# A change to a kernel

A Trainium2 kernel in Tile. Each change is traced through the code before it is run; then its result is given, and at the end why.

## The inputs

From the reference program:

~~~python
D_MODEL = 2048
BATCH = 1
SEQ = 256
DEPTH = 2
CHUNK = 64
EXPAND = 2
D_INNER = EXPAND * D_MODEL
HEAD_DIM = 128
N_HEADS = D_INNER // HEAD_DIM
N_LEFT_CHUNKS = 8
BAND = (N_LEFT_CHUNKS + 1) * CHUNK
REL_CLIP = 256
N_REL = 2 * REL_CLIP + 1
Q_BLOCK = 128
N_A_LAYERS = DEPTH // 2
N_B_LAYERS = DEPTH - N_A_LAYERS
EPS = 1e-6
NEG_INF = -1e30
kernel_name = "yoco_chunked_relbias_forgetting_attn"
_drawn_inputs = setup_inputs
def setup_inputs(seed: int = 0) -> dict:
    key = jax.random.key(seed)
    ks = jax.random.split(key, 16)
    f32 = jnp.float32
    d_scale = D_MODEL ** -0.5
    out_scale = 0.5 * D_INNER ** -0.5
    x = jax.random.normal(ks[0], (BATCH, SEQ, D_MODEL), f32)
    a_norm = 1.0 + 0.02 * jax.random.normal(ks[1], (N_A_LAYERS, D_MODEL), f32)
    a_w_in = d_scale * jax.random.normal(ks[2], (N_A_LAYERS, D_MODEL, 4 * D_INNER), f32)
    a_rel_bias = 0.1 * jax.random.normal(ks[3], (N_A_LAYERS, N_HEADS, N_REL), f32)
    a_w_out = out_scale * jax.random.normal(ks[4], (N_A_LAYERS, D_INNER, D_MODEL), f32)
    kv_norm = 1.0 + 0.02 * jax.random.normal(ks[5], (D_MODEL,), f32)
    kv_w = d_scale * jax.random.normal(ks[6], (D_MODEL, 2 * D_INNER), f32)
    f_w = d_scale * jax.random.normal(ks[7], (D_MODEL, N_HEADS), f32)
    f_b = jnp.linspace(1.0, 5.0, N_HEADS, dtype=f32) + 0.1 * jax.random.normal(ks[8], (N_HEADS,), f32)
    b_norm = 1.0 + 0.02 * jax.random.normal(ks[9], (N_B_LAYERS, D_MODEL), f32)
    b_w_in = d_scale * jax.random.normal(ks[10], (N_B_LAYERS, D_MODEL, 2 * D_INNER), f32)
    b_w_out = out_scale * jax.random.normal(ks[11], (N_B_LAYERS, D_INNER, D_MODEL), f32)
    final_norm = 1.0 + 0.02 * jax.random.normal(ks[12], (D_MODEL,), f32)
    return {"x": x, "a_norm": a_norm, "a_w_in": a_w_in, "a_rel_bias": a_rel_bias,
            "a_w_out": a_w_out, "kv_norm": kv_norm, "kv_w": kv_w, "f_w": f_w,
            "f_b": f_b, "b_norm": b_norm, "b_w_in": b_w_in, "b_w_out": b_w_out,
            "final_norm": final_norm}
def setup_inputs(seed=0):
    import zlib
    import numpy as np
    out = dict(_drawn_inputs(seed))
    spreads = {}
    factors = {'a_norm': 8.0,
     'a_rel_bias': 8.0,
     'kv_norm': 8.0,
     'f_w': 2.932,
     'b_norm': 8.0,
     'final_norm': 2.903}
    for name, (base, spread) in spreads.items():
        noise = np.random.default_rng([zlib.crc32(name.encode()), seed]).standard_normal(out[name].shape)
        drawn = base * np.exp(spread * noise) if base else spread * noise
        out[name] = __import__('jax').numpy.asarray(drawn.astype(out[name].dtype))
    for name, factor in factors.items():
        out[name] = (out[name] * factor).astype(out[name].dtype)
    return out
~~~

## The kernel

This version passes the check below.

~~~python
import numpy as np
from contextlib import ExitStack
import concourse.bass as bass
import concourse.tile as tile
from concourse import mybir
from concourse.masks import make_identity
from concourse._compat import with_exitstack
F32 = mybir.dt.float32
F32R = mybir.dt.float32r
AF = mybir.ActivationFunctionType
OP = mybir.AluOpType
AX = mybir.AxisListType
P = 128
S = 256
NT = S // P
D = 2048
DI = 4096
H = 32
DH = 128
CHUNK = 64
REL = 256
NREL = 2 * REL + 1
EPS = 1e-6
NEG = -1e30
SCALE = DH ** -0.5
KD = D // P
KI = DI // P
HG = 2
NG = H // HG
GC = HG * DH
UN = 512
KB = 2
SQ = 32
RAW = 5
DEPTH = 2
LATE = 8
KEPT = 5
BIG = 8
TERMS = 8
QK_STEPS = {0: 1, 1: 1, 2: 1, 3: 1, 4: 1, 5: 1, 6: 1, 7: 1}
PV_STEPS = {0: 2, 1: 2, 2: 1, 3: 1, 5: 1, 6: 1, 7: 1}
B1_STEPS = {0: 1, 1: 1, 2: 1, 3: 1, 4: 1, 5: 1, 6: 1, 7: 1}
B2_STEPS = {0: 2, 1: 1, 3: 1, 4: 1, 5: 1, 6: 1}
BO_STEPS = {i: 1 for i in range(16)}
def r32(ap):
    return ap.bitcast(F32)
@with_exitstack
def trunk(ctx, tc, x, a_norm, a_w_in, a_rel, a_w_out, kv_norm, kv_w, f_w, f_b,
          b_norm, b_w_in, b_w_out, final_norm, out):
    nc = tc.nc
    pe, act, dve, pool, sp = nc.tensor, nc.scalar, nc.vector, nc.gpsimd, nc.sync
    const = ctx.enter_context(tc.tile_pool(name="const", bufs=1))
    big = ctx.enter_context(tc.tile_pool(name="big", bufs=16))
    stream = ctx.enter_context(tc.tile_pool(name="stream", bufs=3))
    att = ctx.enter_context(tc.tile_pool(name="att", bufs=1))
    small = ctx.enter_context(tc.tile_pool(name="small", bufs=2))
    ps_acc = ctx.enter_context(tc.tile_pool(name="ps_acc", bufs=4, space=bass.MemoryType.PSUM))
    ps_at = ctx.enter_context(tc.tile_pool(name="ps_at", bufs=4, space=bass.MemoryType.PSUM))
    dram = ctx.enter_context(tc.tile_pool(name="dram", bufs=1, space=bass.MemoryType.DRAM))
    def bank(name):
        return ps_at.tile([P, 512], F32, name=name, tag="at")
    def big_tile(shape, dt, name):
        return big.tile(shape, dt, name=name, tag="big")
    xf = x.rearrange("b (t p) d -> p (b t) d", p=P)
    of = out.rearrange("b (t p) d -> p (b t) d", p=P)
    ident = const.tile([P, P], F32, name="ident")
    make_identity(nc, ident)
    gain = const.tile([P, 3 * KD], F32, name="gain")
    warm = const.tile([P, 1], F32, name="warm")
    pool.memset(warm, 0.0)
    act.activation(warm, warm, AF.Exp)
    def load_gains(norms, k0, eng):
        n = len(norms) * KD
        grow = small.tile([2 * KD, P], F32, name=f"grow{k0}", tag="grow", bufs=1)
        for i, g in enumerate(norms):
            eng.dma_start(out=grow[i * KD:(i + 1) * KD, :], in_=g.rearrange("(k p) -> k p", p=P))
        ps = bank(f"gain_ps{k0}")
        pe.transpose(ps[:, :n], grow[:n], ident[:n, :n])
        dve.tensor_copy(gain[:, k0:k0 + n], ps[:, :n])
    load_gains([a_norm], 0, act)
    GA, GKV, GB = 0, KD, 2 * KD
    triu = const.tile([P, P], F32, name="triu")
    pool.memset(triu, 1.0)
    pool.affine_select(out=triu, in_=triu, compare_op=OP.is_ge, fill=0.0, base=0,
                       pattern=[[1, P]], channel_multiplier=-1)
    ones = const.tile([P, P], F32, name="ones")
    pool.memset(ones, 1.0)
    def rstd_of(ssq, name, n=NT):
        v = small.tile([P, n], F32, name=f"v_{name}", tag="rs_v")
        dve.tensor_scalar(v, ssq, 1.0 / D, EPS, op0=OP.mult, op1=OP.add)
        sd = small.tile([P, n], F32, name=f"sd_{name}", tag="rs_sd")
        act.activation(sd, v, AF.Sqrt)
        y = small.tile([P, n], F32, name=f"y_{name}", tag="rs_y")
        dve.reciprocal(y, sd)
        r = const.tile([P, n], F32, name=f"rstd_{name}")
        e = small.tile([P, n], F32, name=f"e_{name}", tag="rs_e")
        dve.tensor_mul(e, y, y)
        dve.tensor_mul(e, e, v)
        dve.tensor_scalar(e, e, -0.5, 1.5, op0=OP.mult, op1=OP.add)
        dve.tensor_mul(r, y, e)
        if n < NT:
            return r, None
        hr = const.tile([P, n], F32, name=f"half_{name}")
        dve.tensor_scalar(hr, r, 0.5, None, op0=OP.mult)
        return r, hr
    class Stat:
        def __init__(self, name, n):
            self.hi = [big_tile([P, BIG, S], F32R, name=f"{name}h{i}") for i in range(n // BIG)]
            self.lo = [big_tile([P, BIG, S], F32R, name=f"{name}l{i}") for i in range(n // BIG)]
        def h(self, k):
            return self.hi[k // BIG][:, k % BIG, :]
        def l(self, k):
            return self.lo[k // BIG][:, k % BIG, :]
    def split_x(dst, src_ps, k, g0):
        hi, lo = dst.h(k), dst.l(k)
        gk = gain[:, g0 + k:g0 + k + 1]
        act.activation(hi, src_ps, AF.Copy, scale=gk)
        dve.scalar_tensor_tensor(lo, src_ps, gk, r32(hi), op0=OP.mult, op1=OP.subtract)
    def x_to_T(src, k0, outs):
        for c in range(0, 4, 2):
            ps = bank(f"xT_{k0 + c}")
            for i in range(2):
                for t in range(NT):
                    pe.transpose(ps[:, i * S + t * P:i * S + (t + 1) * P],
                                 src[t][:, (c + i) * P:(c + i + 1) * P], ident)
            for i in range(2):
                for dst, g0 in outs:
                    split_x(dst, ps[:, i * S:(i + 1) * S], k0 + c + i, g0)
    def mm3(acc, lhs, k, t, hi, lo, nk):
        ts = slice(t * P, (t + 1) * P)
        pe.matmul(acc[t], lhs.h(k)[:, ts], hi, start=k == 0, stop=False)
        pe.matmul(acc[t], lhs.h(k)[:, ts], lo, start=False, stop=False)
        pe.matmul(acc[t], lhs.l(k)[:, ts], hi, start=False, stop=k == nk - 1)
    class Feed:
        def __init__(self, specs):
            self.todo = ((spec, b) for spec in specs for b in range(spec["nk"] // KB))
            self.ready = []
            self.loads = []
        def load(self):
            for spec, b in self.todo:
                raw = stream.tile([P, KB, UN], F32, name=f"{spec['name']}_raw{b}", tag="raw", bufs=RAW)
                width = UN // len(spec["segs"])
                wr = spec["w"].rearrange("(k p) c -> p k c", p=P)
                for i, c in enumerate(spec["segs"]):
                    sp.dma_start(out=raw[:, :, i * width:(i + 1) * width],
                                 in_=wr[:, b * KB:(b + 1) * KB, c:c + width])
                self.loads.append((spec, b, raw))
                return
        def prepare(self):
            self.load()
            if not self.loads:
                return
            spec, b, raw = self.loads.pop(0)
            nm, h = spec["name"], b - (spec["nk"] // KB - spec["late"])
            if 0 <= h < spec["kept"]:
                both = big_tile([P, 2, KB, UN], F32R, f"{nm}_keep{b}")
                hi, lo = both[:, 0], both[:, 1]
            else:
                hi = stream.tile([P, KB, UN], F32R, name=f"{nm}_hi{b}", tag="hi")
                lo = stream.tile([P, KB, UN], F32R, name=f"{nm}_lo{b}", tag="lo")
            act.activation(hi, raw, AF.Copy)
            self.split = dve.tensor_sub(lo, raw, r32(hi))
            self.ready.append((hi, lo))
        def get(self):
            while len(self.ready) <= DEPTH:
                n = len(self.ready)
                self.prepare()
                if len(self.ready) == n:
                    break
            return self.ready.pop(0)
    def spec(name, w, segs, nk, late=0, kept=0):
        return dict(name=name, w=w, segs=segs, nk=nk, late=late, kept=kept)
    specs = []
    for g in range(NG):
        specs.append(spec(f"aqk{g}", a_w_in, [g * GC, DI + g * GC], KD))
        specs.append(spec(f"avg{g}", a_w_in, [2 * DI + g * GC, 3 * DI + g * GC], KD))
    for u in range(4):
        specs.append(spec(f"ao{u}", a_w_out, [u * UN], KI))
    for g in range(NG):
        specs.append(spec(f"bkv{g}", kv_w, [g * GC, DI + g * GC], KD))
        specs.append(spec(f"bqg{g}", b_w_in, [g * GC, DI + g * GC], KD))
    for u in range(4):
        last = u == 3
        specs.append(spec(f"bo{u}", b_w_out, [u * UN], KI, LATE if last else 0, KEPT if last else 0))
    feed = Feed(specs)
    order = iter(specs)
    def unit(lhs):
        sp_ = next(order)
        nk, nb = sp_["nk"], sp_["nk"] // KB
        acc = [ps_acc.tile([P, UN], F32, name=f"{sp_['name']}_acc{t}", tag="acc") for t in range(NT)]
        held = []
        for b in range(nb):
            hi, lo = feed.get()
            hold = b >= nb - sp_["late"]
            if hold:
                held.append((b, hi, lo))
            for j in range(KB):
                for t in range(1 if hold else NT):
                    mm3(acc, lhs, b * KB + j, t, hi[:, j], lo[:, j], nk)
            yield acc
        for b, hi, lo in held:
            for j in range(KB):
                mm3(acc, lhs, b * KB + j, 1, hi[:, j], lo[:, j], nk)
    def flip(dst, src, i):
        for j in range(P // SQ):
            dve.transpose(dst[j * SQ:(j + 1) * SQ, ..., i * SQ:(i + 1) * SQ],
                          src[i * SQ:(i + 1) * SQ, ..., j * SQ:(j + 1) * SQ])
    def evac_scaled(acc, c0, c1, rs, dst):
        for t in range(NT):
            act.activation(dst[:, t], acc[t][:, c0:c1], AF.Copy, scale=rs[:, t:t + 1])
    def split(src, tag):
        hi = att.tile(list(src.shape), F32R, name=f"{tag}h", tag=f"{tag}h")
        act.activation(hi, src, AF.Copy)
        lo = att.tile(list(src.shape), F32R, name=f"{tag}l", tag=f"{tag}l")
        dve.tensor_sub(lo, src, r32(hi))
        return hi, lo
    def dot3(out_, a, b, stop=True):
        pe.matmul(out_, a[0], b[0], start=True, stop=False)
        pe.matmul(out_, a[0], b[1], start=False, stop=False)
        pe.matmul(out_, a[1], b[0], start=False, stop=stop)
    def attention(g, bias1, bias0, qkT, vg, half, ocat):
        kh, kl = split(qkT[:, HG:], "wide")
        qh, ql = split(qkT[:, :HG, P:], "q1")
        yield
        s1p = bank("s1p")[:, :].rearrange("p (i s) -> p i s", i=HG)
        s0p = bank("s0p")[:, :HG * P].rearrange("p (i s) -> p i s", i=HG)
        for i in range(HG):
            dot3(s1p[:, i], (qh[:, i], ql[:, i]), (kh[:, i], kl[:, i]))
        for i in range(HG):
            pe.matmul(s0p[:, i], qkT[:, i, :P], qkT[:, HG + i, :P], start=True, stop=True)
        s = att.tile([P, HG, 1 + NT, P], F32, name="s", tag="s")
        sv = s.rearrange("p i c k -> p i (c k)")
        nm = small.tile([P, NT, HG], F32, name="nm")
        sm = small.tile([P, NT, HG], F32, name="sm")
        for t, sp_, s_, bias in ((1, s1p, sv[:, :, P:], bias1), (0, s0p, sv[:, :, :P], bias0)):
            dve.scalar_tensor_tensor(s_, sp_, SCALE, bias, op0=OP.mult, op1=OP.add)
            dve.tensor_reduce(nm[:, t], s_, axis=AX.X, op=OP.max, negate=True)
            for i in range(HG):
                act.activation(s_[:, i], s_[:, i], AF.Exp, bias=nm[:, t, i:i + 1],
                               accum_out=sm[:, t, i:i + 1])
            yield
        pT = att.tile([P, HG, 1 + NT, P], F32, name="pT")
        for b in range(P // SQ):
            flip(pT, s, b)
            yield
        ph, pl = split(pT[:, :, :NT].rearrange("p i c q -> p i (c q)"), "wide")
        c = small.tile([P, NT, HG], F32, name="csc")
        dve.reciprocal(c, sm)
        dve.tensor_mul(c, c, half[:, :, None].to_broadcast([P, NT, HG]))
        (vh, vl, v1), gs = vg()
        op = bank("op").rearrange("p (i s) -> p i s", i=HG)
        for i in range(HG):
            cols = slice(i * DH, (i + 1) * DH)
            dot3(op[:, i], (vh[:, cols], vl[:, cols]), (ph[:, i], pl[:, i]), False)
            pe.matmul(op[:, i, P:], v1[:, cols], pT[:, i, NT], start=False, stop=True)
        for t in range(NT):
            for i in range(HG):
                cols = slice(i * DH, (i + 1) * DH)
                act.activation(gs[:, t, cols], gs[:, t, cols], AF.Copy, scale=c[:, t, i:i + 1])
        yield
        gT = att.tile([P, HG, NT, P], F32, name="gT", tag="s")
        gsv, gTv = gs.rearrange("p t (i d) -> p t i d", d=DH), gT.rearrange("p i t q -> p t i q")
        for b in range(P // SQ):
            flip(gTv, gsv, b)
            if b % 2:
                yield
        oT = att.tile([P, HG, S], F32, name="oT", tag="pT")
        dve.tensor_mul(oT, op, gT.rearrange("p i t q -> p i (t q)"))
        h0 = g * HG
        hi = ocat.hi[h0 // BIG][:, h0 % BIG:h0 % BIG + HG, :]
        lo = ocat.lo[h0 // BIG][:, h0 % BIG:h0 % BIG + HG, :]
        act.activation(hi, oT, AF.Copy)
        dve.tensor_sub(lo, oT, r32(hi))
        yield
    def v_split(acc, c0, rs):
        hi = att.tile([P, GC], F32R, name="vh")
        lo = att.tile([P, GC], F32R, name="vl")
        v1 = att.tile([P, GC], F32, name="v1")
        src = acc[0][:, c0:c0 + GC]
        act.activation(hi, src, AF.Copy, scale=rs[:, 0:1])
        dve.scalar_tensor_tensor(lo, src, rs[:, 0:1], r32(hi), op0=OP.mult, op1=OP.subtract)
        act.activation(v1, acc[1][:, c0:c0 + GC], AF.Copy, scale=rs[:, 1:2])
        return hi, lo, v1
    def flip_rows(qkT, rows_, c0, c1):
        dst = qkT[:, c0:c1].rearrange("p c (t q) -> p t c q", t=NT)
        src = rows_.rearrange("p t (c d) -> p t c d", d=DH)[:, :, c0:c1]
        for b in range(P // SQ):
            flip(dst, src, b)
            yield
    def rows(n, name):
        return att.tile([P, NT, n], F32, name=name, tag=name)
    def heads(name):
        return att.tile([P, 2 * HG, S], F32, name=name, tag="qkT")
    def gate_from(acc, c0, half):
        gs = att.tile([P, NT, GC], F32, name="gs")
        for t in range(NT):
            th = gs[:, t]
            act.activation(th, acc[t][:, c0:c0 + GC], AF.Tanh, scale=half[:, t:t + 1])
            dve.scalar_tensor_tensor(gs[:, t], th, 1.0, acc[t][:, c0:c0 + GC], op0=OP.add, op1=OP.mult)
        return gs
    xT = Stat("xT", KD)
    xs = [big_tile([P, D], F32, name=f"x{t}") for t in range(NT)]
    ssq = const.tile([P, NT, 4], F32, name="ssq")
    def load_x(q):
        cs = slice(q * UN, (q + 1) * UN)
        for t in range(NT):
            sp.dma_start(out=xs[t][:, cs], in_=xf[:, t, cs])
        x_to_T([xs[t][:, cs] for t in range(NT)], q * 4, [(xT, GA)])
    def norm_a():
        junk = att.tile([P, UN], F32, name="junk", tag="s")
        for q in range(4):
            cs = slice(q * UN, (q + 1) * UN)
            for t in range(NT):
                dve.scalar_tensor_tensor(junk, xs[t][:, cs], 1.0, xs[t][:, cs],
                                         op0=OP.mult, op1=OP.mult, accum_out=ssq[:, t, q:q + 1])
        tot = const.tile([P, NT], F32, name="tot")
        dve.tensor_reduce(tot, ssq, axis=AX.X, op=OP.add)
        return rstd_of(tot, "a")
    def first():
        for q in range(1, 4):
            load_x(q)
            yield
            yield
    load_x(0)
    ahead = first()
    oA = Stat("oA", KI)
    side = None
    def side_a(g, accs):
        tb = att.tile([P, HG, S], F32, name="tb", tag="tb", bufs=2)
        for lo_, hi_, c0 in ((0, CHUNK, CHUNK), (CHUNK, P, 0)):
            pool.dma_start(out=tb[lo_:hi_, :, c0:], in_=bass.AP(
                tensor=a_rel.tensor, offset=a_rel.offset + g * HG * NREL + REL + 1 - P + lo_ + c0,
                ap=[[1, hi_ - lo_], [NREL, HG], [1, S - c0]]))
        pool.memset(tb[:CHUNK, :, :CHUNK], NEG)
        bias1 = tb[:, :, ::-1]
        bias0 = tb[:, :, P - 1::-1]
        qk = rows(UN, "qk")
        evac_scaled(accs["qk"], 0, UN, rsA, qk)
        yield
        qkT = heads("qkT")
        yield from flip_rows(qkT, qk, 0, 2 * HG)
        def vg():
            return accs["v"], accs["g"]
        yield from attention(g, bias1, bias0, qkT, vg, halfA, oA)
    def close_vg(accs):
        accs["v"] = v_split(accs["vg"], 0, rsA)
        accs["g"] = gate_from(accs["vg"], GC, halfA)
    def advance(side, n=1):
        if side is not None:
            for _ in range(n):
                next(side, None)
    def drive(gen, side, steps):
        acc = None
        for i, acc in enumerate(gen):
            advance(side, steps.get(i, 0))
        return acc
    def finish(side):
        advance(side, 99)
    prev = None
    for g in range(NG):
        accs = {}
        accs["qk"] = drive(unit(xT),
                           prev if g else ahead, PV_STEPS if g else {i: 1 for i in range(8)})
        if g == 0:
            load_gains([kv_norm, b_norm], KD, pool)
            rsA, halfA = norm_a()
        finish(prev)
        prev = side_a(g, accs)
        advance(prev)
        accs["vg"] = drive(unit(xT), prev, QK_STEPS)
        close_vg(accs)
    x1d = dram.tile([P, NT, D], F32, name="x1d")
    ssq1 = const.tile([P, NT, 4], F32, name="ssq1")
    xkv = Stat("xkv", KD)
    xb = Stat("xb", KD)
    def x1_to_T(xin, u):
        xinT = heads("xinT")
        for _ in flip_rows(xinT, xin, 0, 2 * HG):
            yield
        for i in range(4):
            for dst, g0 in ((xkv, GKV), (xb, GB)):
                split_x(dst, xinT[:, i], u * 4 + i, g0)
            yield
    for u in range(4):
        cs = slice(u * UN, (u + 1) * UN)
        xin = rows(UN, "qk")
        for t in range(NT):
            pool.dma_start(out=xin[:, t], in_=xf[:, t, cs])
        acc = drive(unit(oA), prev, BO_STEPS if u else PV_STEPS)
        finish(prev)
        prev = None
        for t in range(NT):
            dve.tensor_add(xin[:, t], acc[t], xin[:, t])
            pool.dma_start(out=x1d[:, t, cs], in_=xin[:, t])
        if u < 3:
            prev = x1_to_T(xin, u)
        else:
            x_to_T([xin[:, t] for t in range(NT)], u * 4, [(xkv, GKV), (xb, GB)])
        for t in range(NT):
            act.activation(att.tile([P, UN], F32, name="junk", tag="s"), xin[:, t], AF.Square, accum_out=ssq1[:, t, u:u + 1])
    tot1 = const.tile([P, NT], F32, name="tot1")
    dve.tensor_reduce(tot1, ssq1, axis=AX.X, op=OP.add)
    rsB, halfB = rstd_of(tot1, "b")
    fw = att.tile([P, KD, H], F32, name="fw", tag="s")
    pool.dma_start(out=fw, in_=f_w.rearrange("(k p) h -> p k h", p=P))
    fwh = att.tile([P, KD, H], F32R, name="fwh", tag="wideh")
    fwl = att.tile([P, KD, H], F32R, name="fwl", tag="widel")
    act.activation(fwh, fw, AF.Copy)
    dve.tensor_sub(fwl, fw, r32(fwh))
    fb = const.tile([P, H], F32, name="fb")
    pool.dma_start(out=fb, in_=bass.AP(tensor=f_b.tensor, offset=f_b.offset, ap=[[0, P], [1, H]]))
    cum = const.tile([P, NT, H], F32, name="cum")
    cumd = dram.tile([H, S], F32, name="cumd")
    def forget():
        zp = bank("zp")[:H, :S]
        for k in range(KD):
            pe.matmul(zp, fwh[:, k], xkv.h(k), start=k == 0, stop=False)
            pe.matmul(zp, fwl[:, k], xkv.h(k), start=False, stop=False)
            pe.matmul(zp, fwh[:, k], xkv.l(k), start=False, stop=k == KD - 1)
        zT = const.tile([H, S], F32, name="cTs")
        act.activation(zT, zp, AF.Copy)
        yield
        ps = bank("fps")
        for t in range(NT):
            pe.transpose(ps[:, t * H:(t + 1) * H], zT[:, t * P:(t + 1) * P], ident[:H, :H])
        n = NT * H
        wt = att.tile([P, 6, n], F32, name="f_work", tag="s")
        w = {nm: wt[:, i] for i, nm in enumerate(("z", "a", "e", "s", "s2", "q"))}
        w["l"] = const.tile([P, n], F32, name="f_l")
        for t in range(NT):
            dve.scalar_tensor_tensor(w["z"][:, t * H:(t + 1) * H], ps[:, t * H:(t + 1) * H],
                                     rsB[:, t:t + 1], fb, op0=OP.mult, op1=OP.add)
        dve.scalar_tensor_tensor(w["a"], w["z"], -1.0, w["z"], op0=OP.mult, op1=OP.max)
        act.activation(w["e"], w["a"], AF.Exp, scale=-1.0)
        dve.tensor_scalar(w["s2"], w["e"], 2.0, None, op0=OP.add)
        dve.reciprocal(w["s"], w["s2"])
        dve.tensor_mul(w["s"], w["s"], w["e"])
        dve.tensor_mul(w["s2"], w["s"], w["s"])
        dve.tensor_scalar(w["q"], w["s2"], 1.0 / (2 * TERMS + 1), None, op0=OP.mult)
        for i in range(TERMS - 1, 0, -1):
            dve.scalar_tensor_tensor(w["q"], w["q"], 1.0 / (2 * i + 1), w["s2"], op0=OP.add, op1=OP.mult)
        dve.scalar_tensor_tensor(w["q"], w["q"], 1.0, w["s"], op0=OP.add, op1=OP.mult)
        dve.tensor_scalar(w["a"], w["z"], 0.0, None, op0=OP.min)
        dve.scalar_tensor_tensor(w["l"], w["q"], -2.0, w["a"], op0=OP.mult, op1=OP.add)
        yield
        cp = bank("cp")
        for t in range(NT):
            for c in range(t + 1):
                pe.matmul(cp[:, t * H:(t + 1) * H], triu if c == t else ones, w["l"][:, c * H:(c + 1) * H],
                          start=c == 0, stop=c == t)
        dve.tensor_copy(cum, cp[:, :n].rearrange("p (t h) -> p t h", t=NT))
        yield
        cT = bank("cT")
        for t in range(NT):
            pe.transpose(cT[:H, t * P:(t + 1) * P], cum[:, t], ident)
        dve.tensor_copy(zT, cT[:H, :S])
        pool.dma_start(out=cumd, in_=zT)
        yield
    oB = Stat("oB", KI)
    def side_b(g, accs):
        cb = att.tile([P, HG, S], F32, name="cb", tag="tb", bufs=2)
        pool.dma_start(out=cb, in_=bass.AP(tensor=cumd.tensor, offset=cumd.offset + g * HG * S,
                                           ap=[[0, P], [S, HG], [1, S]]))
        d0 = att.tile([P, HG, P], F32, name="d0")
        for i in range(HG):
            h = g * HG + i
            act.activation(d0[:, i], cb[:, i, :P], AF.Identity, bias=cum[:, 0, h:h + 1], scale=-1.0)
            act.activation(cb[:, i], cb[:, i], AF.Identity, bias=cum[:, 1, h:h + 1], scale=-1.0)
        for ap in (cb[:, :, P:], d0):
            pool.affine_select(out=ap, in_=ap, compare_op=OP.is_ge, fill=NEG, base=0,
                               pattern=[[0, HG], [-1, P]], channel_multiplier=1)
        qk = rows(UN, "qk")
        evac_scaled(accs["kv"], 0, GC, rsB, qk[:, :, GC:])
        v = v_split(accs["kv"], GC, rsB)
        yield
        qkT = heads("qkT")
        yield from flip_rows(qkT, qk, HG, 2 * HG)
        evac_scaled(accs["qg"], 0, GC, rsB, qk[:, :, :GC])
        gs = gate_from(accs["qg"], GC, halfB)
        yield
        yield from flip_rows(qkT, qk, 0, HG)
        yield from attention(g, cb, d0, qkT, lambda: (v, gs), halfB, oB)
    prev = None
    fg = forget()
    for g in range(NG):
        accs = {}
        accs["kv"] = drive(unit(xkv), prev, B1_STEPS)
        accs["qg"] = drive(unit(xb),
                           prev if g else fg, B2_STEPS if g else {1: 1, 2: 1, 4: 1, 6: 1})
        finish(prev)
        prev = side_b(g, accs)
        advance(prev, 6)
    gfin = big_tile([P, D], F32, name="gfin")
    pool.dma_start(out=gfin, in_=bass.AP(tensor=final_norm.tensor, offset=final_norm.offset, ap=[[0, P], [1, D]]))
    ssq2 = const.tile([P, NT, 4], F32, name="ssq2")
    xg = [big_tile([P, D], F32, name=f"xg{t}") for t in range(NT)]
    def residual(acc, xin, u, t):
        cs = slice(u * UN, (u + 1) * UN)
        dve.tensor_add(xin[:, t], acc[t], xin[:, t])
        act.activation(att.tile([P, UN], F32, name="junk", tag="s"), xin[:, t], AF.Square,
                       accum_out=ssq2[:, t, u:u + 1])
        dve.tensor_mul(xg[t][:, cs], xin[:, t], gfin[:, cs])
    def finish_tile(t):
        tot = const.tile([P, 1], F32, name=f"tot2_{t}")
        dve.tensor_reduce(tot, ssq2[:, t], axis=AX.X, op=OP.add)
        rs, _ = rstd_of(tot, f"f{t}", 1)
        for u in range(4):
            cs = slice(u * UN, (u + 1) * UN)
            if u % 2:
                act.activation(xg[t][:, cs], xg[t][:, cs], AF.Copy, scale=rs)
            else:
                dve.tensor_scalar(xg[t][:, cs], xg[t][:, cs], rs, None, op0=OP.mult)
            sp.dma_start(out=of[:, t, cs], in_=xg[t][:, cs])
    for u in range(4):
        xin = rows(UN, "qk")
        pool.dma_start(out=xin, in_=x1d[:, :, u * UN:(u + 1) * UN])
        last = u == 3
        acc = drive(unit(oB), prev, BO_STEPS)
        finish(prev)
        prev = None
        for t in range(NT):
            residual(acc, xin, u, t)
            if last:
                finish_tile(t)
_INS = ["x", "a_norm", "a_w_in", "a_rel_bias", "a_w_out", "kv_norm", "kv_w", "f_w", "f_b",
        "b_norm", "b_w_in", "b_w_out", "final_norm"]
_LAYER = {"a_norm", "a_w_in", "a_rel_bias", "a_w_out", "b_norm", "b_w_in", "b_w_out"}
def kernel(**inputs):
    import concourse.bacc as bacc
    from concourse.bass_utils import run_bass_kernel_spmd
    nc = bacc.Bacc("TRN2", target_bir_lowering=False, num_devices=1)
    arrays, args = {}, []
    for name in _INS:
        a = np.ascontiguousarray(inputs[name])
        if name in _LAYER:
            a = a.reshape(a.shape[1:])
        arrays[f"in_{name}"] = a
        args.append(nc.dram_tensor(f"in_{name}", a.shape, mybir.dt.from_np(a.dtype), kind="ExternalInput").ap())
    o = nc.dram_tensor("out_0", (1, S, D), F32, kind="ExternalOutput").ap()
    with tile.TileContext(nc) as tc:
        trunk(tc, *args, o)
    r = run_bass_kernel_spmd(nc, [arrays], core_ids=[0])
    return r.results[0]["out_0"]
~~~

## The check

Each version is built for the chip and then run in the instruction-level simulator with its race detector on. The run must end, and the outputs must be finite and agree with the reference within bounds. A version can fail by a data race, a semaphore race, a deadlock, NaN or inf, wrong values, a read of memory that it has not written, or a refusal by the build. The simulator fills memory that was never written with NaN and refuses most reads of bytes that still belong to an earlier tile. Tile gives a tile its slot at its first write; tiles of one tag take their slots in the order in which the code first writes them, while other ready work may be reordered; a deadlock over slots is found when the kernel is built. The race detector takes semaphore waits and drains, with what follows from them, as order. Queue order serves between TensorE's matmuls and transposes, except in the row-tile case below; on another engine it does not order a compute instruction's write after an earlier compute instruction's read, whatever the distance. It also counts as data races, when nothing orders them, two engines on one PSUM bank and 32-partition quadrant, reads included; two matmuls from different row tiles of one tiling mode into one bank and quadrant; and two Pool instructions in which different Q7 cores both read or both write the same 16 partitions, the cores being counted from each operand's start partition. A wait on an engine's compute instruction covers its earlier compute instructions. Most reads of SBUF or PSUM bytes last written under another tensor's name are refused, padding included.

## Change 1, to the kernel above

~~~diff
--- before.py
+++ after.py
@@ -38,10 +38,10 @@
 BIG = 8
 TERMS = 8
 QK_STEPS = {0: 1, 1: 1, 2: 1, 3: 1, 4: 1, 5: 1, 6: 1, 7: 1}
-PV_STEPS = {0: 2, 1: 2, 2: 1, 3: 1, 5: 1, 6: 1, 7: 1}
-B1_STEPS = {0: 1, 1: 1, 2: 1, 3: 1, 4: 1, 5: 1, 6: 1, 7: 1}
+PV_STEPS = {0: 2, 1: 2, 2: 1, 3: 1, 4: 1, 5: 1, 6: 1, 7: 1}
+B1_STEPS = {0: 2, 1: 1, 2: 1, 3: 1, 4: 1, 5: 1, 6: 1, 7: 1}
 B2_STEPS = {0: 2, 1: 1, 3: 1, 4: 1, 5: 1, 6: 1}
-BO_STEPS = {i: 1 for i in range(16)}
+BO_STEPS = {i: 2 if i < 4 else 1 for i in range(16)}
 def r32(ap):
     return ap.bitcast(F32)
 @with_exitstack
@@ -76,8 +76,8 @@
             eng.dma_start(out=grow[i * KD:(i + 1) * KD, :], in_=g.rearrange("(k p) -> k p", p=P))
         ps = bank(f"gain_ps{k0}")
         pe.transpose(ps[:, :n], grow[:n], ident[:n, :n])
-        dve.tensor_copy(gain[:, k0:k0 + n], ps[:, :n])
-    load_gains([a_norm], 0, act)
+        return dve.tensor_copy(gain[:, k0:k0 + n], ps[:, :n])
+    gain_a = load_gains([a_norm], 0, act)
     GA, GKV, GB = 0, KD, 2 * KD
     triu = const.tile([P, P], F32, name="triu")
     pool.memset(triu, 1.0)
@@ -136,6 +136,7 @@
             self.todo = ((spec, b) for spec in specs for b in range(spec["nk"] // KB))
             self.ready = []
             self.loads = []
+            self.splits = []
         def load(self):
             for spec, b in self.todo:
                 raw = stream.tile([P, KB, UN], F32, name=f"{spec['name']}_raw{b}", tag="raw", bufs=RAW)
@@ -159,14 +160,16 @@
                 hi = stream.tile([P, KB, UN], F32R, name=f"{nm}_hi{b}", tag="hi")
                 lo = stream.tile([P, KB, UN], F32R, name=f"{nm}_lo{b}", tag="lo")
             act.activation(hi, raw, AF.Copy)
-            self.split = dve.tensor_sub(lo, raw, r32(hi))
+            self.splits.append(dve.tensor_sub(lo, raw, r32(hi)))
             self.ready.append((hi, lo))
-        def get(self):
+        def fill(self):
             while len(self.ready) <= DEPTH:
                 n = len(self.ready)
                 self.prepare()
                 if len(self.ready) == n:
                     break
+        def get(self):
+            self.fill()
             return self.ready.pop(0)
     def spec(name, w, segs, nk, late=0, kept=0):
         return dict(name=name, w=w, segs=segs, nk=nk, late=late, kept=kept)
@@ -247,6 +250,7 @@
         c = small.tile([P, NT, HG], F32, name="csc")
         dve.reciprocal(c, sm)
         dve.tensor_mul(c, c, half[:, :, None].to_broadcast([P, NT, HG]))
+        yield
         (vh, vl, v1), gs = vg()
         op = bank("op").rearrange("p (i s) -> p i s", i=HG)
         for i in range(HG):
@@ -321,7 +325,9 @@
             load_x(q)
             yield
             yield
-    load_x(0)
+    with tc.issue_after(gain_a.ins):
+        load_x(0)
+        feed.fill()
     ahead = first()
     oA = Stat("oA", KI)
     side = None
@@ -363,7 +369,8 @@
                            prev if g else ahead, PV_STEPS if g else {i: 1 for i in range(8)})
         if g == 0:
             load_gains([kv_norm, b_norm], KD, pool)
-            rsA, halfA = norm_a()
+            with tc.issue_after(feed.splits[4].ins):
+                rsA, halfA = norm_a()
         finish(prev)
         prev = side_a(g, accs)
         advance(prev)
~~~

### Trace

1. The diff, hunk by hunk.
   - Step tables: `PV_STEPS` gains trip 4, `B1_STEPS[0]` becomes 2, and `BO_STEPS` is 2 for trips 0 to 3.
   - `load_gains` returns its final `dve.tensor_copy` as `gain_a`, which touches `gain` and one "at" bank.
   - `Feed` gains a list `splits` and a method `fill`, cut out of `get`; tags raw, hi and lo.
   - `attention` gains one `yield` between the `csc` multiply and `vg()`.
   - `load_x(0)` and `feed.fill()` run under `tc.issue_after(gain_a.ins)`.
   - `norm_a()` runs under `tc.issue_after(feed.splits[4].ins)`.

2. Does `feed.fill()` change what is loaded, or in which slots? With `ready` empty, `while len(self.ready) <= DEPTH` runs three times. Each `prepare` loads one raw tile and pops it at once, giving raw0 to raw2 and hi/lo 0 to 2. The tags have 5, 3 and 3 slots, so no slot is waited for. The first `get` then finds three ready and only pops. In the old code that `get` did the same three prepares, just after `load_x(0)` and before any matmul. The order of raw, hi and lo first writes is therefore unchanged, and later gets prepare one each as before. All three blocks come from `aqk0` with `kept=0`, so no "big" slot is drawn early. No difference in slots.

3. Is index 4 present in `splits` when `norm_a` is called? Three entries come from the fill, and the eight gets of unit `aqk0` (nk=16, KB=2, nb=8) add 0+1·7 = 7. Ten entries exist, so `splits[4]` is block 4 of the first unit. `self.split` has no other reader in the printed code.

4. Can the edge to `gain_a` close a cycle? The block holds Vector work: the subtractions in `split_x` and the three weight splits. Only instructions on that engine receive the edge. `gain_a` needs the gain-row DMA, `ident`, one PE transpose and a bank; none depends on `load_x` or the feed. The target was traced earlier, so the edge runs backwards in the trace. No cycle.

5. Does that edge stand in for a needed wait? `split_x` reads `gk` from `gain`, which `gain_a` writes on the same engine, and the Trainium skill says a Vector read after write is not made safe by queue order. The read is traced by Tile through `gain[:, g0 + k:g0 + k + 1]`, and the manual edge is described as added, so the data dependency stays. How the builder merges two edges between one pair is not printed, and no fault is shown by the lines.

6. Can the edge to `splits[4]` close a cycle? It writes lo4, whose slot is that of lo1, and reads hi4, in the slot of hi1. These are released by the matmuls of b=1, on k=2 and 3. Those k come from `load_x(0)`, which writes k=0 to 3. Nothing here waits on `ssq`, `tot`, `rsA` or `halfA`, nor on the "s" slot that `junk` takes. `norm_a` reads `xs`, whose last quarter comes from `load_x(3)`; in `first()` the calls fall on trips 0, 2 and 4. The ordering pushes `norm_a` behind an instruction that needs nothing from it. Closed.

7. Does `side_a` reach `vg()` before `close_vg` sets `accs["v"]`? Yields in order: 1 after the evacuation, 2 to 5 from `flip_rows`, 6 after the splits, 7 and 8 from the softmax loop, 9 to 12 from the pT flips, 13 new, then `vg()`. One advance plus eight of `QK_STEPS` stops at yield 9. `close_vg` follows, and `vg()` runs only in the next drive. The keys exist.

8. Does `side_a` end in time with the added yield? After `vg()` come 14, then 15 and 16 from the gT flips, then 17 after `oT` and `ocat`. `PV_STEPS` now gives: trip 0 to 11, trip 1 to 13, trip 2 to 14, trip 3 to 15, trip 4 to 16, trip 5 to 17. Middle groups are then done before `close_vg` writes the one-slot vh, vl, v1 and gs again.

9. The last A group meets `unit(oA)`, which reads k=30 and 31 at b=15. Those are the heads of g=15. They are written by trip 5 under the count of step 8, so their writes are traced ten trips ahead of the read. Had the write been traced later, it would have been a read of unwritten bytes; it is not.

10. `side_b`: 1, then 2 to 5 (key flips), 6 after the gate, 7 to 10 (query flips), 11, 12, 13, 14 to 17, new 18, then 19, 20, 21, 22. `advance(prev, 6)` stops at 6, after both `accs["kv"]` and `accs["qg"]` are read out. `B1_STEPS` now sums to 9, reaching 15; `B2_STEPS` sums to 7, reaching 22. `finish(prev)` precedes the next `side_b`, so `qkT`, `cb` and `v` do not overlap in trace order.

11. The last B group meets `unit(oB)`, 16 blocks. Trips 0 to 3 take it from 6 to 14, then one per trip: trip 4 gives 15, trip 11 gives 22. The `ocat` writes of heads 30 and 31 precede yield 22, before b=15 reads them. This holds with four trips to spare.

12. `BO_STEPS` also drives `x1_to_T` during `ao1` to `ao3`. It has 4 flip yields and 4 split yields, so it ends earlier than before. The new `xin` on tag "qk" is requested before the old one is flipped; its DMA waits for the old tile's release, which depends on Vector flips. Those flips need `xinT` in the "qkT" slot and the old `xin`, neither of which needs the new DMA. No cycle appears.

13. Does the new `yield` widen any PSUM hold? At that point s1p and s0p are already read by `scalar_tensor_tensor`, and `op` has not yet been written. Of the four "at" banks, one group's attention takes s1p, s0p and op, and `forget` takes four, its trips unchanged. During the pause `c` lives in a "csc" slot of two, and the pT and wide tiles are not rewritten, since the next group's attention starts after `finish`.

14. Weighing. No operand, shape or buffer size is altered; the changes reorder tracing and add edges to earlier instructions. The riskiest new access is the reading of heads 30 and 31 by `unit(oA)` and `unit(oB)` with one more yield in the way; steps 9 and 11 close it at trips 5 and 11, before b=15. What remains is the handling of the manual edge beside a data edge. The forecast is that this version passes.

Verdict before the run: it passes the check (chance of passing: 90 in 100).

### Result

The version passed the check.

## Why change 1 passed

A near version read memory that it had not written, or went out of bounds:

~~~text
RuntimeError: Attempt to read data for sbuf tensor oBh3_8485 (id: 1361) accessed memory that's potentially conflicting with
  - oAh3_148 (line 63, id: 31)
~~~

From that version to this one:

~~~diff
--- before.py
+++ after.py
@@ -40,7 +40,7 @@
 QK_STEPS = {0: 1, 1: 1, 2: 1, 3: 1, 4: 1, 5: 1, 6: 1, 7: 1}
 PV_STEPS = {0: 2, 1: 2, 2: 1, 3: 1, 4: 1, 5: 1, 6: 1, 7: 1}
-B1_STEPS = {0: 1, 1: 1, 2: 1, 3: 1, 4: 1, 5: 1, 6: 1, 7: 1}
+B1_STEPS = {0: 2, 1: 1, 2: 1, 3: 1, 4: 1, 5: 1, 6: 1, 7: 1}
 B2_STEPS = {0: 2, 1: 1, 3: 1, 4: 1, 5: 1, 6: 1}
-BO_STEPS = {i: 1 for i in range(16)}
+BO_STEPS = {i: 2 if i < 4 else 1 for i in range(16)}
 def r32(ap):
     return ap.bitcast(F32)
~~~

The place that decides is the last B group's write of `ocat` against the reads in `unit(oB)`. `drive` advances the side generator only after a block's matmuls are traced, so the write must fall by trip 14 to precede block 15, which reads k=30 and 31.

With the `yield` before `vg()`, `side_b` has 22 yields, and `ocat` is written in the 22nd advance. `advance(prev, 6)` leaves 16. `BO_STEPS = {i: 2 if i < 4 else 1 for i in range(16)}` reaches 14 at trip 3 and 22 at trip 11, three trips to spare.

In the near version, one step per trip reaches 21 at trip 14 and 22 only after block 15. Heads 30 and 31 of `oBh3` were then read before any traced write, so the read had no dependency on the write, and the bytes still belonged to `oAh3`: the two tensors in the message. The first kernel had 21 yields and just made trip 14.

The `B1_STEPS` edit is not what cures this: earlier groups' generators are exhausted by `finish(prev)`, and the last generator is made after its B1 trips. The deciding rule, a refused read of bytes last written under another name, comes from the check's text and the message.

On a chip. No chip run of this version is shown, and a pass in the simulator leaves that open.

The trace in hindsight. The forecast was right, and step 11 decided it: 6 to 14 over trips 0 to 3, then 22 at trip 11, ahead of block 15. Recounting the 17 yields of `side_a`, the 22 of `side_b`, the ten `splits` entries and the sums 9 and 7 gives the same numbers. One number is false: step 11 closes with four trips to spare, but the advance comes after a block's matmuls, so trip 14 is the last that serves and a write at trip 11 leaves three. Its conclusion stands. Step 11 did not say how the old table would have fared with 22 yields: 22 only at trip 15, after the read. Step 5 left the merging of the manual edge with the data edge open, since the builder is not printed; the pass settles that this kernel builds and runs with it in the simulator.

To carry over. When a yield is added to a generator advanced by a step table, recount for the last group the trip in which its final write is traced, and compare it with the block that reads those bytes, noting whether the advance comes before or after that block's matmuls.
